# Normalised mixer block: window and cross attention, gated convolution, output projection

A Trainium2 kernel in Tile, and a series of changes to it. Each change is traced through the code, then its result is given.

The kernel normalises two column chunks of `xT`, projects them through `w_in`, runs windowed and memory cross attention and a gated convolution, and adds the output projection to the residual, whose normalised sum goes to `yT`. The operands of `mm3` are split into F32R `hi` and `lo` parts, and `mm3` sums three products per block; `group` forms a pair of output tiles from seven block products in steps `s0` to `s6`. TensorE accumulates in PSUM, in two double-bank tags `P0` and `P1` and four single-bank slots of tag `Q`; ScalarE and VectorE evacuate, and with GpSimd split and scale, and the SP queue moves data to and from DRAM scratch such as `Qd`, `Kd` and `Vd`. SBUF tiles share slots by tag (`pth`, `ptl`, `s2`, `u2`, `gt` and others), and a slot passes on only when every access to its tile is done. Semaphores are generated from the tile accesses, so the code fixes the order through data dependences and through the order of first writes within a tag.

## The inputs

The reference program's inputs, by name, type and shape:

~~~text
x_prompt: float32 [1, 1024, 1024]
x_sample: float32 [1, 32, 1024]
cache_attn_k: float32 [1, 1, 128, 2, 64]
cache_attn_v: float32 [1, 1, 128, 2, 64]
cache_conv: float32 [1, 1, 2, 512]
cache_mem_k: float32 [1, 1, 256, 4, 128]
cache_mem_v: float32 [1, 1, 256, 4, 128]
mem_prompt: float32 [1, 256, 1024]
norm_g: float32 [1, 1024]
w_in: float32 [1, 1024, 7424]
attn_sink: float32 [1, 8]
w_pa: float32 [1, 512, 1024]
conv_w: float32 [1, 3, 512]
conv_b: float32 [1, 512]
w_pb: float32 [1, 512, 1024]
mem_norm_g: float32 [1, 1024]
w_mk: float32 [1, 1024, 512]
w_mv: float32 [1, 1024, 512]
w_px: float32 [1, 512, 1024]
w_out: float32 [1, 1024, 1024]
final_g: float32 [1024]
~~~

## The kernel

This version passes the check below. Parts that the changes do not touch are left out, as marked.

~~~python
import numpy as np
import concourse.bass as bass
import concourse.tile as tile
from concourse import mybir
F32 = mybir.dt.float32
F32R = mybir.dt.float32r
AF = mybir.ActivationFunctionType
ALU = mybir.AluOpType
AX = mybir.AxisListType
PSUM = bass.MemoryType.PSUM
DRAM = bass.MemoryType.DRAM
D = 1024
NP = 1024
NS = 32
NT = NP + NS
H = 264
CH = 352
NCH = 3
EPS = 1e-6
BIG = 1e30
XS = 128.0 ** -0.5
T_K, T_V, T_Q, T_GA, T_XQ, T_GX = 0, 1, 2, 6, 10, 14
T_CC, T_HH, T_BB, T_GB, T_MG = 18, 22, 26, 30, 34
C_G, C_MG, C_HALF, C_ONE, C_NSL, C_FG, C_IDENT, C_W = 0, 8, 16, 17, 18, 20, 28, 156
B11, T2, B21, T1, T3, B22, T4 = range(7)
def stream_kernel(tc, A, O):
    nc = tc.nc
    act, dve, pool, pe, sp = nc.scalar, nc.vector, nc.gpsimd, nc.tensor, nc.sync
    from contextlib import ExitStack
    with ExitStack() as ctx:
        sb = ctx.enter_context(tc.tile_pool(name="sb", bufs=1))
        sm = ctx.enter_context(tc.tile_pool(name="sm", bufs=2))
        dr = ctx.enter_context(tc.tile_pool(name="dr", bufs=1, space=DRAM))
        pp = ctx.enter_context(tc.tile_pool(name="pp", bufs=1, space=PSUM))
        pq = ctx.enter_context(tc.tile_pool(name="pq", bufs=4, space=PSUM))
        def move(out, in_):
            out, in_ = (x.bitcast(F32) if x.dtype == F32R else x for x in (out, in_))
            sp.dma_start(out=out, in_=in_)
        def dram(name, shape, dt=F32):
            return dr.tile(shape, dt, name=name, tag=name)
        Qd, XQd = dram("Qd", [4, 2, 128, NT], F32R), dram("XQd", [4, 2, 128, NT], F32R)
        Kd, Vd = dram("Kd", [2, 128, NT], F32R), dram("Vd", [9, 128, 2, 128], F32R)
        MKd, MVd = dram("MKd", [4, 128, 2, 256], F32R), dram("MVd", [4, 128, 2, 2, 128], F32R)
        GAd, GXd = dram("GAd", [4, 128, NT]), dram("GXd", [4, 128, NT])
        MGd = dram("MGd", [24, 128, NT])
        AOd, BOd, XOd = (dram(nm, [4, 128, NT]) for nm in ("AOd", "BOd", "XOd"))
        def half(tag, name, dt=F32, bufs=2, shape=(128, 528)):
            return sb.tile(list(shape), dt, name=name, tag=tag, bufs=bufs)
        def s2_tile(name, shape=(128, 528), dt=F32):
            return half("s2", name, dt, 3, shape)
        turns = [0]
        def bank2(name, i=None):
            if i is None:
                i = turns[0] = 1 - turns[0]
            return pp.tile([128, 2, 512], F32, name=name, tag=f"P{i}")
        def bank(name, shape=(128, 512)):
            return pq.tile(list(shape), F32, name=name, tag="Q")
        def xslot(i, name, dt=F32, n=NT):
            return sb.tile([128, n], dt, name=name, tag=f"X{i}")
        cst = sb.tile([128, C_W], F32, name="cst")
        warm = s2_tile("warm")
        dve.memset(warm, 1.0)
        act.activation(warm[:, 0:1], warm[:, 1:2], AF.Exp)
        wps = bank("wps")
        for i in range(7):
            pe.matmul(wps[:, 0:128], warm[:, 128:256], warm[:, 128:256], start=True, stop=True)
# ... lines 67 to 69 left out
        one = cst[:, C_ONE:C_ONE + 1]
        def sub_lo(eng, lo, x, hi):
            eng.tensor_tensor(out=lo, in0=x, in1=hi.bitcast(F32), op=ALU.subtract)
        def mm3(out, lh, ll, rh, rl, first, last, free=False):
            pe.matmul(out, lh, rh, start=first, stop=False, skip_group_check=free)
            pe.matmul(out, lh, rl, start=False, stop=False, skip_group_check=free)
            pe.matmul(out, ll, rh, start=False, stop=last, skip_group_check=free)
        def raw_load(src, name, width=512):
            r = sb.tile([128, width], F32, name=name, tag="raw", bufs=5)
            move(out=r, in_=src)
            return r
        lon = [0]
        def w_pair(src, name, eng=None):
            n = src.shape[1]
            hi = sb.tile([128, n], F32R, name=f"wh{name}", tag="whi", bufs=4)
            lo = sb.tile([128, n], F32R, name=f"wl{name}", tag="wlo", bufs=4)
            act.copy(hi, src)
            sub_lo(eng or pool, lo, src, hi)
            return hi, lo
        class Weights:
            def __init__(self, nm, pieces, comb=None, engs=None):
                self.nm, self.pieces, self.raws, self.eng, self.engs = nm, pieces, None, comb or pool, engs or [pool] * 7
            def load(self):
                if self.raws is None:
                    self.raws = [raw_load(p, f"r{self.nm}_{i}") for i, p in enumerate(self.pieces)]
            def comb(self, i, a, b, op):
                s = sb.tile([128, 512], F32, name=f"S{i}_{self.nm}", tag="S", bufs=3)
                self.eng.tensor_tensor(out=s, in0=a, in1=b, op=op)
                return s
# ... lines 99 to 118 left out
        def pair(ahead=2):
            i = at[0]
            at[0] += 1
            while len(made) < min(i + 1 + ahead, len(jobs)):
                w, j = jobs[len(made)]
                made.append(w.make(j))
                n = len(made) + 4
                if n < len(jobs):
                    jobs[n][0].load()
            return made[i]
        XA = [[[None, None] for _ in range(7)] for _ in range(2)]
        def quad(t, s, cs):
            if len(cs) == 2:
                return t[:, s * 528:(s + 1) * 528].rearrange("p (c h) -> p c h", c=2)
            return t[:, s * H:(s + 1) * H]
        def pv(ps, cs):
            return ps[:, :, :H] if len(cs) == 2 else ps[:, 0, :H]
        def flat(t, cs):
            return t[:, 0:528].rearrange("p (c h) -> p c h", c=2) if len(cs) == 2 else t[:, 0:H]
        def product(ps, cs, j, w, first, last):
            for i, c in enumerate(cs):
                for k in range(4):
                    kc = slice(k * 128, (k + 1) * 128)
                    mm3(ps[:, i, :H], w[0][:, kc], w[1][:, kc], XA[c][j][0][k], XA[c][j][1][k],
                        first and k == 0, last and k == 3, True)
        late, now = [], [0]
        def defer(n, fn):
            late.append((now[0] + n, fn))
        def step(st):
            st()
            now[0] += 1
            due = [x for x in late if x[0] <= now[0]]
            late[:] = [x for x in late if x[0] > now[0]]
            for _, fn in due:
                fn()
        gn = [0]
        def group(nm, cs, out_tile, c11, done):
            st = {}
            gn[0] += 1
            one_ = gn[0] % 2
            turns[0] = one_
            def acc(nm_, i):
                if len(cs) == 1 and nm_ in ("pa", "pc"):
                    return bank(f"{nm_}{nm}", (128, 1, 512))
                return bank2(f"{nm_}{nm}", i)
            def total(tile, s, ps, first):
                q = quad(st[tile], s, cs)
                dve.tensor_tensor(out=q, in0=pv(ps, cs), in1=flat(st["u2"], cs) if first else q, op=ALU.add)
            def s0():
                st["a"], st["b"] = out_tile(0), out_tile(1)
                st["pa"] = acc("pa", one_)
                product(st["pa"], cs, B11, pair(), True, True)
                st["u2"] = half("u2", f"u2{nm}")
                act.copy(flat(st["u2"], cs), pv(st["pa"], cs))
            def s1():
                p = acc("pb", 1 - one_)
                product(p, cs, T2, pair(), True, True)
                u = flat(st["u2"], cs)
                dve.tensor_tensor(out=u, in0=pv(p, cs), in1=u, op=ALU.add)
            def s2():
                product(st["pa"], cs, B21, pair(), False, True)
                c11(quad(st["a"], 0, cs), pv(st["pa"], cs))
            def s3():
                st["pc"] = acc("pc", 1 - one_)
                product(st["pc"], cs, T1, pair(), True, True)
                total("b", 1, st["pc"], True)
            def s4():
                st["pd"] = acc("pd", one_)
                product(st["pd"], cs, T3, pair(), True, True)
                total("b", 1, st["pd"], False)
            def s5():
                product(st["pc"], cs, B22, pair(), False, True)
                total("a", 1, st["pc"], True)
                done(0, st["a"])
            def s6():
                product(st["pd"], cs, T4, pair(), False, True)
                total("b", 0, st["pd"], True)
                done(1, st["b"])
            return [s0, s1, s2, s3, s4, s5, s6]
        def o_tile(nm):
            return lambda i: sb.tile([128, NT], F32, name=f"o{nm}_{i}", tag="O", bufs=4)
        def in_pieces(fa, fb):
            return [A["w_in"][x] for x in (2 * fa, 2 * fb, 2 * fb + 1, 2 * fa + 1)]
        c0, c1, both = (0,), (1,), (0, 1)
        def tanh_half(out, x):
            act.activation(out, x, AF.Tanh, scale=0.5)
        def one_plus(out, t, x):
            dve.scalar_tensor_tensor(out=out, in0=t, scalar=1.0, in1=x, op0=ALU.add, op1=ALU.mult)
        def split_out(dst, x, scale, nm, n):
            hi = half("pth", f"eh{nm}", F32R)[:, :n]
            lo = half("ptl", f"el{nm}", F32R)[:, :n]
            act.activation(hi, x, AF.Copy, scale=scale)
            dve.scalar_tensor_tensor(out=lo, in0=x, scalar=scale, in1=hi.bitcast(F32), op0=ALU.mult, op1=ALU.subtract)
            move(out=dst(0), in_=hi)
            move(out=dst(1), in_=lo)
        def q_group(nm, t, dst, scale):
            def done(i, o):
                for s in range(2):
                    sl = slice(s * 528, (s + 1) * 528)
                    split_out(lambda l: dst[t + i, l][:, sl], o[:, sl], scale, f"{nm}{i}{s}", 528)
            return group(nm, both, o_tile(nm), act.copy, done)
        def gate_group(nm, t, dst):
            def done(i, o):
                for s in range(2):
                    x = o[:, s * 528:(s + 1) * 528]
                    g = s2_tile(f"g{nm}{i}{s}")
                    tanh_half(g, x)
                    one_plus(x, g, x)
                move(out=dst[t + i], in_=o)
            return group(nm, both, o_tile(nm), act.copy, done)
        CV = {}
        def conv_in_group(f):
            def tap(acc, n, dst, src):
                dve.scalar_tensor_tensor(out=acc[:, dst], in0=src, scalar=cw[:, f, n:n + 1], in1=acc[:, dst],
                                         op0=ALU.mult, op1=ALU.add)
            def taps(u, acc):
                for a, b in ((0, NP), (NP, NT)):
                    for n, d in ((1, 1), (0, 2)):
                        tap(acc, n, slice(a + d, b), u[:, a:b - d])
                tap(acc, 0, slice(NP, NP + 2), cw[:, f, 4:6])
                tap(acc, 1, slice(NP, NP + 1), cw[:, f, 5:6])
            def done(i, o):
                if i == 0:
# ... lines 242 to 251 left out
        def conv_out_group(f):
            def done(i, o):
                acc = CV["acc"]
                if i == 0:
                    pool.tensor_tensor(out=acc, in0=acc, in1=o, op=ALU.mult)
                    return
                for s in range(2):
                    sl = slice(s * 528, (s + 1) * 528)
                    g = s2_tile(f"gb{f}{s}")
                    tanh_half(g, o[:, sl])
                    one_plus(o[:, sl], g, o[:, sl])
                    pool.tensor_tensor(out=o[:, sl], in0=o[:, sl], in1=acc[:, sl], op=ALU.mult)
                move(out=BOd[f], in_=o)
            return group(f"bg{f}", both, o_tile(f"bg{f}"), act.copy, done)
        def mg_group(nm, t):
            def done(i, o):
                x = o[:, 528:] if i == 0 else o
                tanh_half(x, x)
                move(out=MGd[t + i], in_=o)
            return group(nm, both, o_tile(nm), tanh_half, done)
        def q_direct(nm, t):
            for i in range(2):
                w = [w_pair(raw_load(A["w_in"][2 * (T_Q + t + i) + h], f"r{nm}{i}{h}"), f"{nm}{i}{h}", dve)
                     for h in range(2)]
                for c in range(2):
                    ps = bank2(f"pd{nm}{c}{i}")
                    for s in range(2):
                        for kh in range(2):
                            hi, lo = w[kh]
                            for k in range(4):
                                kc = slice(k * 128, (k + 1) * 128)
                                xh, xl = (x[k] for x in XD[c, kh, s])
                                mm3(ps[:, s, :H], hi[:, kc], lo[:, kc], xh, xl, kh + k == 0, kh == 1 and k == 3)
                    hi, lo = (half(tag, f"{tag}{nm}{c}{i}", F32R).rearrange("p (s h) -> p s h", s=2)
                              for tag in ("pth", "ptl"))
                    act.activation(hi, ps[:, :, :H], AF.Copy, scale=0.125)
                    dve.scalar_tensor_tensor(out=lo, in0=ps[:, :, :H], scalar=0.125, in1=hi.bitcast(F32), op0=ALU.mult,
                                             op1=ALU.subtract)
                    for l, x in enumerate((hi, lo)):
                        move(out=Qd[t + i, l].rearrange("p (s c h) -> p s c h", s=2, c=2)[:, :, c], in_=x)
                    yield
        def kv_group(nm, f2):
            w = [w_pair(raw_load(A["w_in"][2 * f + h], f"rkv{f}{h}"), f"kv{f}{h}", dve) for f in f2 for h in range(2)]
            o = [o_tile(nm)(i) for i in range(2)]
            for c in range(2):
                for i in range(2):
                    ps = bank2(f"pd{nm}{c}{i}")
                    for s in range(2):
                        for kh in range(2):
                            hi, lo = w[2 * i + kh]
                            for k in range(4):
                                kc = slice(k * 128, (k + 1) * 128)
                                xh, xl = (x[k] for x in XD[c, kh, s])
                                mm3(ps[:, s, :H], hi[:, kc], lo[:, kc], xh, xl, kh + k == 0, kh == 1 and k == 3)
                    act.copy(o[i].rearrange("p (s c h) -> p s c h", s=2, c=2)[:, :, c], ps[:, :, :H])
                if c == 0:
                    yield
            yield
            move(out=O["attn_k"], in_=o[0][:, 896:1056])
            move(out=O["attn_v"], in_=o[1][:, 896:1056])
            for s in range(2):
                sl = slice(s * 528, (s + 1) * 528)
                split_out(lambda l: Kd[l][:, sl], o[0][:, sl], 1.0, f"{nm}{s}", 528)
                yield
            for j in range(3):
                tiles = [4 * j + i for i in range(4)] if j < 2 else [8]
                n, m = (128, 4) if j < 2 else (NS, 1)
                ps = bank(f"vt{j}").rearrange("p (a b) -> p a b", a=4)
                for i, tt in enumerate(tiles):
                    pe.transpose(ps[:n, i, :], o[1][:, tt * 128:tt * 128 + n], ident)
                hi = half("pth", f"vh{j}", F32R)[:, :512].rearrange("p (a b) -> p a b", a=4)
                lo = half("ptl", f"vl{j}", F32R)[:, :512].rearrange("p (a b) -> p a b", a=4)
                act.copy(hi[:n, :m], ps[:n, :m])
                sub_lo(dve, lo[:n, :m], ps[:n, :m], hi[:n, :m])
                for l, x in enumerate((hi, lo)):
                    move(out=Vd[tiles[0]:tiles[0] + m, :n, l].rearrange("a p d -> p a d"), in_=x[:n, :m])
                yield
        def column_rstd(parts, cols, w, nm):
            ps = bank(f"cs{nm}")
            for j in range(cols):
                for i, a in enumerate(parts):
                    pe.matmul(ps[:w, 2 * j:2 * j + 2], a[:, j * w:(j + 1) * w], one.broadcast_to([128, 2]),
                              start=i == 0, stop=i == len(parts) - 1)
            va = sm.tile([128, 6], F32, name=f"va{nm}", tag="va")
            pv_ = ps[:w, :2 * cols].rearrange("p (j t) -> p j t", t=2)
            dve.tensor_scalar(out=va[:w, :cols].unsqueeze(2), in0=pv_[:, :, 0:1], scalar1=1.0 / D, scalar2=EPS,
                              op0=ALU.mult, op1=ALU.add)
            rs = sm.tile([128, 6], F32, name=f"rs{nm}", tag="rs", bufs=3)
            pool.tensor_tensor(out=rs[:w, :cols], in0=va[:w, :cols], in1=nhalf[:w].broadcast_to([w, cols]), op=ALU.pow)
            return rs
        def spread(out, rs, j, w):
            pe.matmul(out, rs[:w, j:j + 1].broadcast_to([w, 128]), ident[:w, :w], start=True, stop=True)
        def r_chunk(parts, nm):
            rs = column_rstd(parts, 6, 88, nm)
            ps = bank2(f"rp{nm}")
            for j in range(6):
                spread(ps[:, j // 3, (j % 3) * 88:(j % 3 + 1) * 88], rs, j, 88)
            r = half("u2", f"R{nm}")
            act.copy(r.rearrange("p (s h) -> p s h", s=2), ps[:, :, :H])
            return r
        def slot(c, j, l):
            return 14 * c + 2 * j + l
        XR = {}
        def x_load(c, kp, tag):
            t = xslot(tag, f"xr{c}_{kp}")
            move(out=t, in_=A["xT"][c, kp])
            XR.setdefault(c, []).append(t)
        def xk(c, k):
            return XR[c][k // 2][:, (k % 2) * 528:(k % 2 + 1) * 528]
        def x_squares(c):
            tot = None
            for k in range(8):
                s = half("gt", f"sq{c}_{k}", F32, 3)
                act.activation(s, xk(c, k), AF.Square)
                if tot is None:
                    tot = s
                else:
                    dve.tensor_tensor(out=tot, in0=tot, in1=s, op=ALU.add)
            return tot
        def x_norm(c, R):
            for k in range(8):
                dve.scalar_tensor_tensor(out=xk(c, k), in0=xk(c, k), scalar=cst[:, C_G + k:C_G + k + 1], in1=R,
                                         op0=ALU.mult, op1=ALU.mult)
        def xb(c, kh, s, kk):
            return XR[c][2 * kh + kk].rearrange("p (k s h) -> p k s h", k=2, s=2)[:, :, s]
        def operand(c, j, tiles=None):
            hi, lo = tiles or [xslot(slot(c, j, l), f"x{'hl'[l]}{c}_{j}", F32R) for l in range(2)]
            if tiles is None:
                XA[c][j] = [[t[:, k * H:(k + 1) * H] for k in range(4)] for t in (hi, lo)]
            return hi, lo
        XD = {}
        def put(op, kk, src):
            hi, lo = (t[:, kk * 528:(kk + 1) * 528].rearrange("p (k h) -> p k h", k=2) for t in op)
            act.copy(hi, src)
            sub_lo(dve, lo, src, hi)
        def x_blocks(c, b12):
            ops = {}
            for kh, s, j in ((0, 0, B11), (0, 1, None), (1, 0, B21), (1, 1, B22)):
                ops[kh, s] = op = operand(c, j, b12 if j is None else None)
                XD[c, kh, s] = [[t[:, k * H:(k + 1) * H] for k in range(4)] for t in op]
            for kh in range(2):
                for kk in range(2):
                    for s in range(2):
                        put(ops[kh, s], kk, xb(c, kh, s, kk))
        def x_sums(c):
            def comb(out, a, b):
                dve.tensor_tensor(out=out, in0=a, in1=b, op=ALU.subtract)
            def pieces(tag):
                return [half(tag, f"{tag}t{c}{kk}").rearrange("p (k h) -> p k h", k=2) for kk in range(2)]
# ... lines 401 to 414 left out
            for kk in range(2):
                put(t4, kk, u[kk])
        MT, MS, mps = [], {}, {}
        def mem_load(i):
            t = half(("qh", "kw", "vw", "ao")[i], f"memt{i}")[:, :512]
            move(out=t, in_=A["memT"][:, i * 512:(i + 1) * 512])
            MT.append(t)
        def mem_scale(i):
            s = s2_tile(f"msq{i}")[:, :512]
            act.activation(s, MT[i], AF.Square)
            if i == 0:
                MS["acc"] = s
            else:
                dve.tensor_tensor(out=MS["acc"], in0=MS["acc"], in1=s, op=ALU.add)
            for k in range(2):
                v = MT[i][:, k * 256:(k + 1) * 256]
                g = cst[:, C_MG + 2 * i + k:C_MG + 2 * i + k + 1]
                act.activation(v, v, AF.Copy, scale=g)
        def mt(k):
            return MT[k // 2][:, (k % 2) * 256:(k % 2 + 1) * 256]
        def mv_step(k, w):
            if k == 0:
                for m in range(2):
                    mps[m] = bank(f"mvp{m}")
            for m in range(2):
                pe.matmul(mps[m], mt(k)[:, m * 128:(m + 1) * 128], w, start=k == 0, stop=k == 7)
        def mem_w(src, name, tag, bufs):
            t = sb.tile([128, 528 if tag in ("qh", "kw", "vw", "ao") else 512], F32, name=name, tag=tag, bufs=bufs)[:, :512]
            move(out=t, in_=src)
            return t
        def mem_rstd():
            MS["rs"] = rs = column_rstd([MS["acc"][:, :256], MS["acc"][:, 256:]], 2, 128, "m")
            ps = bank("rpm")
            for m in range(2):
                spread(ps[:, m * 128:(m + 1) * 128], rs, m, 128)
            MS["rm"] = rm = s2_tile("rm")[:, :256]
            act.copy(rm, ps[:, :256])
        def mv_out():
            for m in range(2):
                mo = s2_tile(f"mvo{m}")[:, :512]
                act.activation(mo, mps[m], AF.Copy, scale=MS["rs"][:, m:m + 1])
                move(out=O["mem_v"][m], in_=mo)
                hi = half("pth", f"mvh{m}", F32R)[:, :512]
                lo = half("ptl", f"mvl{m}", F32R)[:, :512]
                act.copy(hi, mo)
                sub_lo(dve, lo, mo, hi)
                for l, x in enumerate((hi, lo)):
                    move(out=MVd[:, :, m, l].rearrange("h p d -> p h d"),
                         in_=x.rearrange("p (h d) -> p h d", h=4))
        def mk_step(f):
            w = wmk[2 * f:2 * f + 2]
            if f % 2 == 0:
                mps["k", f // 2] = bank(f"mkp{f}")
            ps = mps["k", f // 2][:, (f % 2) * 256:(f % 2 + 1) * 256]
            for k in range(8):
                cs = slice((k % 4) * 128, (k % 4 + 1) * 128)
                pe.matmul(ps, w[k // 4][:, cs], mt(k), start=k == 0, stop=k == 7, skip_group_check=True)
        def mk_out():
            for g in range(2):
                mo = s2_tile(f"mko{g}")[:, :512]
                mv_, rm = mo.rearrange("p (f n) -> p f n", f=2), MS["rm"].unsqueeze(1).broadcast_to([128, 2, 256])
                dve.tensor_tensor(out=mv_, in0=mps["k", g].rearrange("p (f n) -> p f n", f=2), in1=rm, op=ALU.mult)
                move(out=O["mem_k"][2 * g:2 * g + 2].rearrange("f p n -> p f n"), in_=mv_)
                hi = half("pth", f"mkh{g}", F32R)[:, :512]
                lo = half("ptl", f"mkl{g}", F32R)[:, :512]
                act.copy(hi, mo)
                sub_lo(dve, lo, mo, hi)
                for l, x in enumerate((hi, lo)):
                    move(out=MKd[2 * g:2 * g + 2, :, l].rearrange("f p n -> p f n"),
                         in_=x.rearrange("p (f n) -> p f n", f=2))
        def softmax(s2v, src, n, w, cols, nmx, scale, den):
            for j in range(cols):
                act.activation(s2v[:n, j, :w], src[:n, j, :w], AF.Exp, bias=nmx[:n, j:j + 1], scale=scale,
                               accum_out=den[:n, j:j + 1])
        def normalise(s2v, n, w, cols, rd):
            for j in range(cols):
                act.activation(s2v[:n, j, :w], s2v[:n, j, :w], AF.Copy, scale=rd[:n, j:j + 1])
        def split_pt(ps, nm, n, p=128):
            h = half("pth", f"pth{nm}", F32R)
            l = half("ptl", f"ptl{nm}", F32R)
            act.copy(h[:p, n], ps[:p, n])
            sub_lo(dve, l[:p, n], ps[:p, n], h[:p, n])
            return h, l
        def sink_column(s2v, w, skt):
            act.copy(s2v[:, :, w:w + 1], skt.unsqueeze(2))
        def sink_norm(s2v, n, w, nm):
            mx = sm.tile([128, 4], F32, name=f"mx{nm}", tag="mx", bufs=3)
            dve.tensor_reduce(out=mx[:n, :2], in_=s2v[:n, :2, :w + 1], axis=AX.X, op=ALU.max, negate=True)
            den = sm.tile([128, 4], F32, name=f"den{nm}", tag="den", bufs=3)
            softmax(s2v, s2v, n, w + 1, 2, mx, 1.0, den)
            rd = sm.tile([128, 4], F32, name=f"rd{nm}", tag="rd", bufs=3)
            dve.reciprocal(rd[:n, :2], den[:n, :2])
            normalise(s2v, n, w, 2, rd)
        def cross_softmax(Sv, s2v, n, cols, nm):
            mx = sm.tile([128, 4], F32, name=f"mx{nm}", tag="mx", bufs=3)
            dve.tensor_reduce(out=mx[:n, :cols], in_=Sv[:n, :cols], axis=AX.X, op=ALU.max, negate=True)
            dve.tensor_scalar(out=mx[:n, :cols], in0=mx[:n, :cols], scalar1=XS, scalar2=None, op0=ALU.mult)
            den = sm.tile([128, 4], F32, name=f"den{nm}", tag="den", bufs=3)
            softmax(s2v, Sv, n, 256, cols, mx, XS, den)
            rd = sm.tile([128, 4], F32, name=f"rd{nm}", tag="rd", bufs=3)
            dve.reciprocal(rd[:n, :cols], den[:n, :cols])
            normalise(s2v, n, 256, cols, rd)
        C = {}
        KV, QT = {}, {}
        class Window:
            def __init__(self, b, t):
                self.b, self.t, self.nm = b, t, f"w{b}_{t}"
# ... lines 522 to 540 left out
            def scores(self):
# ... lines 542 to 545 left out
                S = [bank(f"S{nm}_{kv}") for kv in range(2)]
# ... lines 547 to 556 left out
            def turn(self):
                ps = bank(f"pt{self.nm}").rearrange("p (a k q) -> p a k q", a=2, k=2)
                self.m = self.w // 128
                for a in range(self.m):
                    for kv in range(2):
                        pe.transpose(ps[:, a, kv], self.s2[:, kv, a * 128:(a + 1) * 128], ident)
                self.p = split_pt(ps.rearrange("p a k q -> p (a k q)"), self.nm, slice(0, self.m * 256))
# ... lines 564 to 577 left out
        class WindowSample:
# ... lines 579 to 597 left out
            def scores(self):
                S = [bank(f"Ss{kv}") for kv in range(2)]
# ... lines 600 to 631 left out
        MKV = {}
        class Cross:
            def __init__(self, h, u):
                self.h, self.u, self.nm = h, u, f"x{h}_{u}"
# ... lines 636 to 649 left out
            def scores(self):
                mk = MKV[self.h][0]
                S = bank(f"S{self.nm}").rearrange("p (c j) -> p c j", c=2)
                for i in range(2):
                    qs = slice(i * 128, (i + 1) * 128)
                    mm3(S[:, i], self.q[:, 0, qs], self.q[:, 1, qs], mk[:, 0], mk[:, 1], True, True)
                self.s2 = s2_tile(f"s{self.nm}")[:, :512].rearrange("p (c j) -> p c j", c=2)
                cross_softmax(S, self.s2, 128, 2, self.nm)
            def turn(self):
                ps = bank(f"pt{self.nm}")
                for m in range(2):
                    for i in range(2):
                        c = (2 * m + i) * 128
                        pe.transpose(ps[:, c:c + 128], self.s2[:, i, m * 128:(m + 1) * 128], ident)
                self.p = split_pt(ps, self.nm, slice(0, 512))
            def out(self):
                mv = MKV[self.h][1]
                o = bank(f"o{self.nm}")[:, :256]
                for m in range(2):
                    c = slice(m * 256, (m + 1) * 256)
                    mm3(o, mv[:, m, 0], mv[:, m, 1], self.p[0][:, c], self.p[1][:, c], m == 0, m == 1)
                dve.tensor_tensor(out=self.ao, in0=o, in1=self.g, op=ALU.mult)
                move(out=XOd[self.h, :, self.ts], in_=self.ao)
        class CrossSample:
            def __init__(self, g):
                self.g, self.nm = g, f"xs{g}"
# ... lines 676 to 694 left out
            def scores(self):
                S = bank(f"S{self.nm}").rearrange("p (c j) -> p c j", c=2)
                for h in range(2):
                    c = slice(h * 256, (h + 1) * 256)
                    mm3(S[:NS, h], self.q[:, 0, h], self.q[:, 1, h], self.mk[0][:, c], self.mk[1][:, c], True, True)
                self.s2 = s2_tile(f"s{self.nm}")[:, :512].rearrange("p (c j) -> p c j", c=2)
                cross_softmax(S, self.s2, NS, 2, self.nm)
            def turn(self):
                ps = bank(f"pt{self.nm}")
                for m in range(2):
                    for h in range(2):
                        c = (m * 2 + h) * NS
                        pe.transpose(ps[:, c:c + NS], self.s2[:NS, h, m * 128:(m + 1) * 128], ident[:NS, :NS])
                self.p = split_pt(ps, self.nm, slice(0, 4 * NS))
            def out(self):
                o = bank(f"o{self.nm}")[:, :64].rearrange("p (h n) -> p h n", h=2)
                for m in range(2):
                    for a, b in ((0, 0), (0, 1), (1, 0)):
                        for h in range(2):
                            cs = slice((m * 2 + h) * NS, (m * 2 + h + 1) * NS)
                            hs = slice(m * 256 + h * 128, m * 256 + (h + 1) * 128)
                            pe.matmul(o[:, h], self.mv[a][:, hs], self.p[b][:, cs],
                                      start=(m == 0 and a + b == 0 and h == 0), stop=(m == 1 and a == 1 and h == 1))
                dve.tensor_tensor(out=self.ao, in0=o, in1=self.gx, op=ALU.mult)
                move(out=XOd[2 * self.g:2 * self.g + 2, :, NP:NT].rearrange("h p n -> p h n"), in_=self.ao)
        G = []
        def add(nm, fa, fb, steps):
            w = Weights(nm, in_pieces(fa, fb))
            jobs.extend((w, j) for j in range(7))
            G.append(steps)
        cw = sb.tile([128, 4, 6], F32, name="cw")
        nco = sb.tile([128, 4, 4], F32, name="nco")
# ... lines 727 to 732 left out
        for t in (0, 2):
            add(f"gx{t}", T_GX + t, T_GX + t + 1, gate_group(f"gx{t}", t, GXd))
        for f in range(4):
            add(f"ch{f}", T_CC + f, T_HH + f, conv_in_group(f))
            add(f"bg{f}", T_BB + f, T_GB + f, conv_out_group(f))
        for t in range(0, 24, 2):
            add(f"mg{t}", T_MG + t, T_MG + t + 1, mg_group(f"mg{t}", t))
        move(out=cst, in_=A["consts"])
        wmv = []
        for i in range(4):
            mem_load(i)
            for k in (2 * i, 2 * i + 1):
                wmv.append(mem_w(A["w_mv"][k], f"rmv{k}", ("whi", "wlo")[k // 4], 4))
                if 0 < k < 5:
                    x_load(0, k - 1, slot(1, (T1, T2)[(k - 1) // 2], (k - 1) % 2))
        for k in range(4):
            x_load(1, k, slot(1, (T4, T3)[k // 2], k % 2))
        wmk = [mem_w(A["w_mk"][k], f"rmk{k}", *(("S", 3), ("qh", 2), ("kw", 2), ("vw", 2), ("ao", 2), ("raw", 5))[max(k - 2, 0)])
               for k in range(8)]
        for i in range(4):
            mem_scale(i)
            for k in (2 * i, 2 * i + 1):
                mv_step(k, wmv[k])
        sq = [x_squares(c) for c in range(2)]
        R0 = r_chunk([sq[0]], "x0")
        mk_step(0)
        x_norm(0, R0)
        mem_rstd()
        mk_step(1)
        R1 = r_chunk([sq[1]], "x1")
        x_blocks(0, [xslot(slot(0, T4, l), f"b12{l}", F32R) for l in range(2)])
        kv = kv_group("kv", (T_K, T_V))
        mk_step(2)
        mk_step(3)
        x_norm(1, R1)
        mk_out()
        next(kv)
        mv_out()
        x_blocks(1, [sb.tile([128, NT], F32R, name=f"b12c1{l}", tag="O", bufs=4) for l in range(2)])
        next(kv)
        x_sums(0)
        qd = q_direct("q0", 0)
        next(qd)
        x_sums(1)
        for _ in range(3):
            next(qd)
            next(kv, None)
        C["dist"] = sb.tile([128, 256], F32, name="dist")
        move(out=C["dist"], in_=A["dists"][:, :256])
        sk = sb.tile([128, 10], F32, name="sk")
# ... lines 783 to 785 left out
        for i in range(n_first):
            for n, st in enumerate(G[i]):
                step(st)
                if i == 0:
                    next(kv, None)
        win = [Window(b, t) for b in range(8) for t in range(4)]
        units = win + [WindowSample()] + [Cross(h, u) for h in range(4) for u in range(4)] + [CrossSample(0), CrossSample(1)]
# ... lines 793 to 795 left out
        end = events[-1][0] + 1
        for i, st in enumerate(steps):
            step(st)
            while events and events[0][0] * (len(steps) - 8) <= i * end:
                _, k, what = events.pop(0)
                getattr(units[k], what)()
        assert not events and not late
        SRC = AOd, BOd, XOd
        BR = {(0, 0): (0, 1, 14, 15), (0, 2): (2, 3, 16, 17), (0, 1): (4, 5, 18, 19),
              (1, 0): (8, 9, 22, 23), (1, 2): (10, 11, 24, 25), (1, 1): (12, 13, 26, 27)}
        ZX = 6, 7, 20, 21
        RAW = "qh", "kw", "vw", "ao", "pth", "ptl"
# ... lines 808 to 837 left out
        def z_tile(c, f):
            if (c, f // 2) not in ZS:
                nm = f"z{c}_{f // 2}"
                ZS[c, f // 2] = sb.tile([128, NT], F32, name=nm, tag="O", bufs=4) if c else xslot(ZX[f // 2], nm)
            return ZS[c, f // 2][:, (f % 2) * 528:(f % 2 + 1) * 528]
        def z_split(c, f):
            if f % 2 == 0:
                home = (BR[c, 0] + BR[c, 2])[f:f + 2]
                ZO[c, f // 2] = [xslot(home[l], f"zo{c}{f}{l}", F32R) for l in range(2)]
            hi, lo = (t[:, (f % 2) * 528:(f % 2 + 1) * 528] for t in ZO[c, f // 2])
            z = z_tile(c, f)
            act.copy(hi, z)
            sub_lo(dve, lo, z, hi)
# ... lines 851 to 870 left out
        ahead = {0: (0, 2), 6: (0, 1), 14: (1, 0), 22: (1, 2), 30: (1, 1)}
        for i, (c, br, f) in enumerate(yseq):
            if i in ahead:
                bt[ahead[i]] = branch(*ahead[i])
            y_tile(i, bt[c, br])
        RT, SQ = {}, {}
        def result(c, g):
            return RT[c, g // 2][:, (g % 2) * 528:(g % 2 + 1) * 528]
        def residual(c):
            for p in range(4):
                RT[c, p] = t = xslot(BR[c, 1][p], f"res{c}{p}")
                move(out=t, in_=A["xT"][c, p])
        def out_tile(n):
            c, s, f = oseq[n]
            w = [piece(48 + 2 * n + h) for h in range(2)]
            ss = range(2) if s is None else (s,)
            ps = bank2(f"wo{n}") if s is None else bank(f"wo{n}", (128, 1, 512))
            for i, s_ in enumerate(ss):
                for k in range(8):
                    kc = slice((k % 4) * 128, (k % 4 + 1) * 128)
                    ts = slice((k % 2) * 528 + s_ * H, (k % 2) * 528 + (s_ + 1) * H)
                    zh, zl = (t[:, ts] for t in ZO[c, k // 2])
                    mm3(ps[:, i, :H], w[k // 4][0][:, kc], w[k // 4][1][:, kc], zh, zl, k == 0, k == 7)
            sl = slice(ss[0] * H, (ss[-1] + 1) * H)
            r = result(c, f)[:, sl]
            rv = r.rearrange("p (s h) -> p s h", h=H)
            dve.tensor_tensor(out=rv, in0=ps[:, :, :H], in1=rv, op=ALU.add)
            q = s2_tile(f"rsq{n}")[:, :len(ss) * H]
            act.activation(q, r, AF.Square)
            if f:
                dve.tensor_tensor(out=q, in0=q, in1=SQ[c, s], op=ALU.add)
            SQ[c, s] = q
            if f in (0, 2, 4):
                act.activation(r, r, AF.Copy, scale=cst[:, C_FG + f:C_FG + f + 1])
        def finish(c, s):
            nm = f"o{c}{s}"
            q = SQ[0, None][:, s * H:(s + 1) * H] if c == 0 else SQ[c, s]
            rs = column_rstd([q], 3, 88, nm)
            ps = bank(f"rp{nm}")[:, :H]
            for j in range(3):
                spread(ps[:, j * 88:(j + 1) * 88], rs, j, 88)
            R = half("u2", f"R{nm}")[:, :H]
            act.copy(R, ps)
            for g in range(8):
                r = result(c, g)[:, s * H:(s + 1) * H]
                if g in (0, 2, 4):
                    pool.tensor_tensor(out=r, in0=r, in1=R, op=ALU.mult)
                else:
                    dve.scalar_tensor_tensor(out=r, in0=r, scalar=cst[:, C_FG + g:C_FG + g + 1], in1=ps, op0=ALU.mult,
                                             op1=ALU.mult)
                move(out=O["yT"][c, g][:, s * H:(s + 1) * H], in_=r)
        residual(0)
        residual(1)
        for n in range(len(oseq)):
            out_tile(n)
            if n in (9, 10):
                finish(0, n - 9)
            if n == 17:
                finish(1, 0)
        finish(1, 1)
def _tiles(w):
    k, n = w.shape[0] // 128, w.shape[1] // 128
    return w.reshape(k, 128, n, 128).transpose(2, 1, 0, 3)
def _halves(w):
    return _tiles(w).reshape(-1, 128, 2, 512).transpose(0, 2, 1, 3).reshape(-1, 128, 512)
def _w_in(w_in, heads):
    q, k, v, ga, bb, cc, hh, gb, xq, gx, mg = np.split(
        w_in, [512, 640, 768, 1280, 1792, 2304, 2816, 3328, 3840, 4352], axis=1)
    return _halves(np.concatenate([k, v, q[:, heads], ga[:, heads], xq, gx, cc, hh, bb, gb, mg], axis=1))
def _consts(x):
    c = np.zeros((128, C_W), np.float32)
    c[:, C_IDENT:C_IDENT + 128] = np.eye(128)
    for kv in range(2):
        c[:, C_NSL + kv] = -(2.0 ** -(kv * 4 + np.arange(128) // 32 + 1.0))
    c[:, C_HALF] = -0.5
    c[:, C_ONE] = 1.0
    c[:, C_G:C_G + 8] = x["norm_g"][0].reshape(8, 128).T
    c[:, C_MG:C_MG + 8] = x["mem_norm_g"][0].reshape(8, 128).T
    c[:, C_FG:C_FG + 8] = x["final_g"].reshape(8, 128).T
    return c
def _dists():
    c = np.zeros((128, 416), np.float32)
    i, j = np.arange(128)[:, None], np.arange(256)[None, :]
    d = np.abs(i + 128 - j).astype(np.float32)
    lo = 64 * (i // 64)
    c[:, 0:256] = np.where((j >= lo) & (j < lo + 192), d, np.float32(BIG))
    c[:, 256:416] = np.abs(i % 32 + 128 - np.arange(160)[None, :])
    return c
def _layout(x):
# ... lines 960 to 981 left out
_OUTS = {"yT": (2, 8, 128, 528), "attn_k": (128, 160), "attn_v": (128, 160), "conv": (128, 4, 4),
         "mem_k": (4, 128, 256), "mem_v": (2, 128, 512)}
def kernel(**inputs):
# ... lines 985 to 988 left out
    A = {n: nc.dram_tensor(f"in_{n}", v.shape, mybir.dt.from_np(v.dtype), kind="ExternalInput").ap()
         for n, v in arrays.items()}
    O = {n: nc.dram_tensor(f"out_{n}", s, F32, kind="ExternalOutput").ap() for n, s in _OUTS.items()}
# ... lines 992 to 995 left out
    def kv(t, lo, hi):
        return np.ascontiguousarray(t[:, lo:hi].T).reshape(1, 1, hi - lo, 2, 64)
    def cv(lo):
        return np.ascontiguousarray(o["conv"][:, :, lo:lo + 2].transpose(2, 1, 0)).reshape(1, 1, 2, 512)
# ... lines 1000 to 1005 left out
~~~

## The check

Each version is built for the chip and then run in the instruction-level simulator with its race detector on. The run must end, and the outputs must be finite and agree with the reference within bounds. A version can fail by a data race (a PSUM bank conflict among them), a semaphore race, a deadlock, NaN or inf, wrong values, a read of memory that it has not written, or a refusal by the build. The simulator fills memory that was never written with NaN and refuses most reads of bytes that still belong to an earlier tile. Tile gives a tile its slot at its first write; tiles of one tag take their slots in the order in which the code first writes them, while other ready work may be reordered; a deadlock over slots is found when the kernel is built.

## Change 1, to the kernel above

This one passes the check and is taken as given; a later change starts from it.

~~~diff
--- before.py
+++ after.py
@@ -204,9 +204,8 @@
             act.activation(out, x, AF.Tanh, scale=0.5)
         def one_plus(out, t, x):
             dve.scalar_tensor_tensor(out=out, in0=t, scalar=1.0, in1=x, op0=ALU.add, op1=ALU.mult)
-        def split_out(dst, x, scale, nm, n):
-            hi = half("pth", f"eh{nm}", F32R)[:, :n]
-            lo = half("ptl", f"el{nm}", F32R)[:, :n]
+        def split_out(dst, x, scale, nm, n, tags=(("pth", 2), ("ptl", 2))):
+            hi, lo = (half(tag, f"e{l}{nm}", F32R, bufs)[:, :n] for l, (tag, bufs) in enumerate(tags))
             act.activation(hi, x, AF.Copy, scale=scale)
             dve.scalar_tensor_tensor(out=lo, in0=x, scalar=scale, in1=hi.bitcast(F32), op0=ALU.mult, op1=ALU.subtract)
             move(out=dst(0), in_=hi)
~~~

## Change 2, to the kernel above

This one passes the check and is taken as given; a later change starts from it.

~~~diff
--- before.py
+++ after.py
@@ -33,9 +33,9 @@
         dr = ctx.enter_context(tc.tile_pool(name="dr", bufs=1, space=DRAM))
         pp = ctx.enter_context(tc.tile_pool(name="pp", bufs=1, space=PSUM))
         pq = ctx.enter_context(tc.tile_pool(name="pq", bufs=4, space=PSUM))
-        def move(out, in_):
+        def move(out, in_, eng=sp):
             out, in_ = (x.bitcast(F32) if x.dtype == F32R else x for x in (out, in_))
-            sp.dma_start(out=out, in_=in_)
+            eng.dma_start(out=out, in_=in_)
         def dram(name, shape, dt=F32):
             return dr.tile(shape, dt, name=name, tag=name)
         Qd, XQd = dram("Qd", [4, 2, 128, NT], F32R), dram("XQd", [4, 2, 128, NT], F32R)
~~~

## Change 3, on top of change 1

~~~diff
--- before.py
+++ after.py
@@ -281,8 +281,8 @@
                                 kc = slice(k * 128, (k + 1) * 128)
                                 xh, xl = (x[k] for x in XD[c, kh, s])
                                 mm3(ps[:, s, :H], hi[:, kc], lo[:, kc], xh, xl, kh + k == 0, kh == 1 and k == 3)
-                    hi, lo = (half(tag, f"{tag}{nm}{c}{i}", F32R).rearrange("p (s h) -> p s h", s=2)
-                              for tag in ("pth", "ptl"))
+                    hi, lo = (half(tag, f"q{l}{nm}{c}{i}", F32R, 3 if tag == "gt" else 2).rearrange(
+                        "p (s h) -> p s h", s=2) for l, tag in enumerate(("gt", "gt") if c else ("pth", "ptl")))
                     act.activation(hi, ps[:, :, :H], AF.Copy, scale=0.125)
                     dve.scalar_tensor_tensor(out=lo, in0=ps[:, :, :H], scalar=0.125, in1=hi.bitcast(F32), op0=ALU.mult,
                                              op1=ALU.subtract)
~~~

The change makes `q_direct` place its `hi` and `lo` tiles in the three-buffer tag `gt` when `c` is 1, keeping `pth` and `ptl` when `c` is 0, and renames them. Two things are to be checked: whether the `gt` slots held since `x_squares` are released before these tiles need them, and whether each `hi` stays intact until its `lo` subtraction and its `move` to `Qd` have read it.

`x_squares` writes eight `gt` tiles for each `c`. Seven are read by the add into `tot`; the first is `tot`, read by the matmuls of `column_rstd`. `R0 = r_chunk([sq[0]], "x0")` and `R1 = r_chunk([sq[1]], "x1")` both stand before `qd = q_direct("q0", 0)`. The banks of their `column_rstd` calls come from `Q`, four slots: `mvp0`, `mvp1` and `mkp0` hold three, and `csx0`, `csm`, `rpm`, `csx1` follow one another through the fourth, freed by a `va` read or the copy to `rm`. None of this needs a `q_direct` tile, so both totals are released.

With `c` = 1, `hi` and `lo` of `i` = 0 take two `gt` slots and `hi` of `i` = 1 the third. `lo` of `i` = 1 is the fourth tile on three slots. A slot passes on only after every access to its tile, so the new `lo` waits for an earlier tile's readers. For the first `hi` those are its subtraction, which writes the second tile, and its `move` to `Qd`, and neither needs a tile of `i` = 1. The 128 by 528 shape and three buffers match `x_squares`.

Verdict: it passes the check.

Result: the version passed the check.

## Change 4, on top of change 3

~~~diff
--- before.py
+++ after.py
@@ -310,7 +310,7 @@
             move(out=O["attn_v"], in_=o[1][:, 896:1056])
             for s in range(2):
                 sl = slice(s * 528, (s + 1) * 528)
-                split_out(lambda l: Kd[l][:, sl], o[0][:, sl], 1.0, f"{nm}{s}", 528)
+                split_out(lambda l: Kd[l][:, sl], o[0][:, sl], 1.0, f"{nm}{s}", 528, (("s2", 3), ("u2", 2)))
                 yield
             for j in range(3):
                 tiles = [4 * j + i for i in range(4)] if j < 2 else [8]
@@ -318,8 +318,8 @@
                 ps = bank(f"vt{j}").rearrange("p (a b) -> p a b", a=4)
                 for i, tt in enumerate(tiles):
                     pe.transpose(ps[:n, i, :], o[1][:, tt * 128:tt * 128 + n], ident)
-                hi = half("pth", f"vh{j}", F32R)[:, :512].rearrange("p (a b) -> p a b", a=4)
-                lo = half("ptl", f"vl{j}", F32R)[:, :512].rearrange("p (a b) -> p a b", a=4)
+                hi = half("s2", f"vh{j}", F32R, 3)[:, :512].rearrange("p (a b) -> p a b", a=4)
+                lo = half("s2", f"vl{j}", F32R, 3)[:, :512].rearrange("p (a b) -> p a b", a=4)
                 act.copy(hi[:n, :m], ps[:n, :m])
                 sub_lo(dve, lo[:n, :m], ps[:n, :m], hi[:n, :m])
                 for l, x in enumerate((hi, lo)):
@@ -340,8 +340,7 @@
             return rs
         def spread(out, rs, j, w):
             pe.matmul(out, rs[:w, j:j + 1].broadcast_to([w, 128]), ident[:w, :w], start=True, stop=True)
-        def r_chunk(parts, nm):
-            rs = column_rstd(parts, 6, 88, nm)
+        def r_chunk(rs, nm):
             ps = bank2(f"rp{nm}")
             for j in range(6):
                 spread(ps[:, j // 3, (j % 3) * 88:(j % 3 + 1) * 88], rs, j, 88)
@@ -441,8 +440,8 @@
             t = sb.tile([128, 528 if tag in ("qh", "kw", "vw", "ao") else 512], F32, name=name, tag=tag, bufs=bufs)[:, :512]
             move(out=t, in_=src)
             return t
-        def mem_rstd():
-            MS["rs"] = rs = column_rstd([MS["acc"][:, :256], MS["acc"][:, 256:]], 2, 128, "m")
+        def mem_spread():
+            rs = MS["rs"]
             ps = bank("rpm")
             for m in range(2):
                 spread(ps[:, m * 128:(m + 1) * 128], rs, m, 128)
@@ -738,8 +737,10 @@
             add(f"mg{t}", T_MG + t, T_MG + t + 1, mg_group(f"mg{t}", t))
         move(out=cst, in_=A["consts"])
         wmv = []
+        mem_load(0)
         for i in range(4):
-            mem_load(i)
+            if i < 3:
+                mem_load(i + 1)
             for k in (2 * i, 2 * i + 1):
                 wmv.append(mem_w(A["w_mv"][k], f"rmv{k}", ("whi", "wlo")[k // 4], 4))
                 if 0 < k < 5:
@@ -753,17 +754,20 @@
             for k in (2 * i, 2 * i + 1):
                 mv_step(k, wmv[k])
         sq = [x_squares(c) for c in range(2)]
-        R0 = r_chunk([sq[0]], "x0")
+        r0 = column_rstd([sq[0]], 6, 88, "x0")
+        MS["rs"] = column_rstd([MS["acc"][:, :256], MS["acc"][:, 256:]], 2, 128, "m")
         mk_step(0)
+        R0 = r_chunk(r0, "x0")
         x_norm(0, R0)
-        mem_rstd()
         mk_step(1)
-        R1 = r_chunk([sq[1]], "x1")
+        r1 = column_rstd([sq[1]], 6, 88, "x1")
         x_blocks(0, [xslot(slot(0, T4, l), f"b12{l}", F32R) for l in range(2)])
         kv = kv_group("kv", (T_K, T_V))
         mk_step(2)
         mk_step(3)
+        R1 = r_chunk(r1, "x1")
         x_norm(1, R1)
+        mem_spread()
         mk_out()
         next(kv)
         mv_out()
@@ -905,6 +909,7 @@
             nm = f"o{c}{s}"
             q = SQ[0, None][:, s * H:(s + 1) * H] if c == 0 else SQ[c, s]
             rs = column_rstd([q], 3, 88, nm)
+            yield
             ps = bank(f"rp{nm}")[:, :H]
             for j in range(3):
                 spread(ps[:, j * 88:(j + 1) * 88], rs, j, 88)
@@ -918,15 +923,19 @@
                     dve.scalar_tensor_tensor(out=r, in0=r, scalar=cst[:, C_FG + g:C_FG + g + 1], in1=ps, op0=ALU.mult,
                                              op1=ALU.mult)
                 move(out=O["yT"][c, g][:, s * H:(s + 1) * H], in_=r)
+            yield
         residual(0)
         residual(1)
         for n in range(len(oseq)):
             out_tile(n)
-            if n in (9, 10):
-                finish(0, n - 9)
-            if n == 17:
-                finish(1, 0)
-        finish(1, 1)
+            if n in (9, 17):
+                fin = [finish(n // 16, s) for s in range(2 - n // 16)]
+            if n in (9, 11, 17, 18):
+                for x in fin:
+                    next(x)
+        fin = finish(1, 1)
+        next(fin)
+        next(fin)
 def _tiles(w):
     k, n = w.shape[0] // 128, w.shape[1] // 128
     return w.reshape(k, 128, n, 128).transpose(2, 1, 0, 3)
~~~

The change moves the `kv_group` splits to tags `s2` and `u2`, computes `column_rstd` ahead of `r_chunk` and `mem_spread`, prefetches `mem_load`, and turns `finish` into a generator. Two things are to be checked: whether every `finish` generator is advanced through its stores to `yT`, and whether `rpm` in `mem_spread` can get a `Q` slot without waiting on work ordered behind `rm`.

At `n` = 9 the loop makes `finish(0, 0)` and `finish(0, 1)` and advances both, and at 11 it advances both again. `finish(1, 0)` is advanced at 17 and 18, `finish(1, 1)` by the two closing `next(fin)` lines. The first step stops behind `column_rstd`; the second runs through the eight stores to `O["yT"]`. That place holds.

`Q` has four slots. `mvp0` and `mvp1` hold two. `csx0`, `csm` and `csx1` pass through the other two, each freed by its `va` read, and leave them to `mkp0` and `mkp2`. `mem_spread` then first writes `rpm` with 2 + 2 = 4 slots held.

`mkp0` and `mkp2` are released by `mk_out`, whose multiply reads `MS["rm"]`, filled from `rpm` by `act.copy(rm, ps[:, :256])`. `mvp0` and `mvp1` are released by `mv_out`, which writes `mvo0` and `mvo1` on `s2`. First writes on `s2` run `rm`, `mko0`, `mko1`, `mvo0`, `mvo1`, so `mvo0` cannot precede `rm`. `rm` waits for `rpm`, and `rpm` for one of these four banks: the circle closes.

Verdict: it deadlocks.

Result: the version deadlocked.

~~~text
DeadlockException: Deadlock detected!
Tile rpm_358 (needed by I-359, InstMatmult from kernel.py::342) is waiting for a slot of tag 'Q' of pool 'pq' (bufs=4); all of that tag's slots are held by mkp0_255, mkp2_324, mvp0_156, mvp1_157.
Tile xh0_6_679 (needed by I-681, InstTensorCopy from kernel.py::383) is waiting for a slot of tag 'X12' of pool 'sb' (bufs=1); all of that tag's slots are held by b120_300.
Tile S4_q2_1137 (needed by I-1138, InstTensorTensor from kernel.py::97) is waiting for a slot of tag 'S' of pool 'sb' (bufs=3); all of that tag's slots are held by S1_q2_1010, S2_q2_1012, S3_q2_1105.
Tile pdq001_863 (needed by I-864, InstMatmult from kernel.py::74) is waiting for a slot of tag 'P0' of pool 'pp' (bufs=1); all of that tag's slots are held by pdq000_697.
[cut]
~~~

## Change 5, on top of change 2

~~~diff
--- before.py
+++ after.py
@@ -326,8 +326,8 @@
                 for l, x in enumerate((hi, lo)):
                     move(out=Vd[tiles[0]:tiles[0] + m, :n, l].rearrange("a p d -> p a d"), in_=x[:n, :m])
                 yield
-        def column_rstd(parts, cols, w, nm):
-            ps = bank(f"cs{nm}")
+        def column_rstd(parts, cols, w, nm, pair_=False):
+            ps = bank2(f"cs{nm}")[:, 0] if pair_ else bank(f"cs{nm}")
             for j in range(cols):
                 for i, a in enumerate(parts):
                     pe.matmul(ps[:w, 2 * j:2 * j + 2], a[:, j * w:(j + 1) * w], one.broadcast_to([128, 2]),
@@ -897,6 +897,9 @@
             dve.tensor_tensor(out=rv, in0=ps[:, :, :H], in1=rv, op=ALU.add)
             q = s2_tile(f"rsq{n}")[:, :len(ss) * H]
             act.activation(q, r, AF.Square)
+            if c and f == 7:
+                SQ[c, s] = [SQ[c, s], q]
+                return
             if f:
                 dve.tensor_tensor(out=q, in0=q, in1=SQ[c, s], op=ALU.add)
             SQ[c, s] = q
@@ -904,8 +907,9 @@
                 act.activation(r, r, AF.Copy, scale=cst[:, C_FG + f:C_FG + f + 1])
         def finish(c, s):
             nm = f"o{c}{s}"
-            q = SQ[0, None][:, s * H:(s + 1) * H] if c == 0 else SQ[c, s]
-            rs = column_rstd([q], 3, 88, nm)
+            q = SQ[c, s] if c else [SQ[0, None][:, s * H:(s + 1) * H]]
+            rs = column_rstd(q, 3, 88, nm)
+            yield
             ps = bank(f"rp{nm}")[:, :H]
             for j in range(3):
                 spread(ps[:, j * 88:(j + 1) * 88], rs, j, 88)
~~~

The change gives `column_rstd` an optional `bank2` accumulator, keeps the last square of each `c` = 1 sum as a separate part in `SQ`, and adds a `yield` to `finish` after its `column_rstd`. Two things are to be checked: whether both parts in `SQ` stay live in `s2` until `column_rstd` has summed them, and whether the calls of `finish` execute its body through the stores to `yT`.

For `c` = 1 and `f` = 7, `out_tile` stores `SQ[c, s] = [SQ[c, s], q]`: the running sum and the last square, two tiles on the three slots of `s2`. A slot is kept until every emitted access to its tile is done, and `column_rstd(q, 3, 88, nm)` would read both parts, with `start` on the first and `stop` on the last. That place rests on the call being emitted, and the call stands in the body of `finish`.

The added `yield` makes `finish` a generator function. Calling one builds a generator object and executes no line of the body. The callers are still the bare statements `finish(0, n - 9)` for `n` in (9, 10), `finish(1, 0)` and `finish(1, 1)`; each drops its object without a `next`.

So neither `column_rstd` nor the loop over `g` is emitted for any of the four. The four bodies hold 4 x 8 = 32 stores of 128 by 264, exactly the (2, 8, 128, 528) of `yT`. Without them `yT` is never written, and the simulator's NaN fill is what comes back.

Verdict: it produces NaN or inf.

Result: the version produced NaN or inf.

~~~text
output 0 (1, 1024, 1024): relative error nan (under 2e-2 is asked for); farthest at (0, 0, 0): nan for 8.985556602478027; 1048576 of 1048576 elements are not finite
output 1 (1, 32, 1024): relative error nan (under 2e-2 is asked for); farthest at (0, 0, 0): nan for -16.62464141845703; 32768 of 32768 elements are not finite
output 2 (1, 1, 128, 2, 64): relative error 5.887e-07 (under 2e-2 is asked for); farthest at (0, 0, 96, 1, 55): 2.3014397621154785 for 2.3014349937438965
output 3 (1, 1, 128, 2, 64): relative error 5.958e-07 (under 2e-2 is asked for); farthest at (0, 0, 100, 0, 57): 2.4175047874450684 for 2.417509078979492
output 4 (1, 1, 2, 512): relative error 9.891e-07 (under 2e-2 is asked for); farthest at (0, 0, 1, 369): 5.906154155731201 for 5.90614652633667
[cut]
~~~
